# A change to a kernel

A Trainium2 kernel in Tile. Each change is traced through the code before it is run; then its result is given, and at the end why.

## The inputs

From the reference program:

~~~python
D_MODEL = 1024
BATCH = 1
SEQ = 1024
DEPTH = 2
GRID_W = 64
CTX_LEN = 256
CHUNK = 64
ROPE_THETA = 10000.0
RET_HEADS = 4
RET_DH = 64
RET_W = RET_HEADS * RET_DH
GLA_HEADS = 4
GLA_DK = 48
GLA_DV = 96
GLA_KW = GLA_HEADS * GLA_DK
GLA_VW = GLA_HEADS * GLA_DV
GLA_RANK = 16
GLA_TAU = 16.0
RWKV_HEADS = 6
RWKV_DH = 64
RWKV_W = RWKV_HEADS * RWKV_DH
RWKV_W_RANK = 64
RWKV_A_RANK = 64
RWKV_G_RANK = 128
MIX_W = RET_W + GLA_VW + RWKV_W
RET_COLS = (RET_W, RET_W, RET_W, RET_W)
GLA_COLS = (GLA_KW, GLA_KW, GLA_VW, GLA_VW, GLA_RANK, GLA_RANK)
RWKV_COLS = (RWKV_W, RWKV_W, RWKV_W, RWKV_W_RANK, RWKV_W_RANK, RWKV_A_RANK, RWKV_G_RANK)
RET_IN = 4 * RET_W
GLA_IN = 2 * GLA_KW + 2 * GLA_VW + 2 * GLA_RANK
RWKV_IN = 3 * RWKV_W + 2 * RWKV_W_RANK + RWKV_A_RANK + RWKV_G_RANK
IN_W = RET_IN + GLA_IN + RWKV_IN
FFN_HIDDEN = -(-8 * D_MODEL // (3 * 256)) * 256
kernel_name = "hybrid_retnet_gla_rwkv7_prefix_dit_block"
_first_inputs = setup_inputs
~~~

The reference program's inputs, by name, type and shape:

~~~text
x: float32 [1, 1024, 1024]
c: float32 [1, 1024]
ctx: float32 [1, 256, 1024]
c_ctx: float32 [1024]
w_mod: float32 [2, 1024, 6144]
b_mod: float32 [2, 6144]
norm_mix_pre: float32 [2, 1024]
norm_mix_post: float32 [2, 1024]
norm_ffn_pre: float32 [2, 1024]
norm_ffn_post: float32 [2, 1024]
w_in: float32 [2, 1024, 3680]
ret_norm: float32 [2, 256]
gla_wa2_f: float32 [2, 16, 192]
gla_ba_f: float32 [2, 192]
gla_wa2_b: float32 [2, 16, 192]
gla_ba_b: float32 [2, 192]
gla_norm: float32 [2, 96]
rw_conv: float32 [2, 3, 1472]
rw_w0_f: float32 [2, 384]
rw_w2_f: float32 [2, 64, 384]
rw_w0_b: float32 [2, 384]
rw_w2_b: float32 [2, 64, 384]
rw_a0: float32 [2, 384]
rw_a2: float32 [2, 64, 384]
rw_g2: float32 [2, 128, 384]
rw_k_k: float32 [2, 384]
rw_k_a: float32 [2, 384]
rw_r_k: float32 [2, 6, 64]
rw_ln_w: float32 [2, 384]
rw_ln_b: float32 [2, 384]
w_out: float32 [2, 1024, 1024]
w_ffn_gate: float32 [2, 1024, 2816]
w_ffn_up: float32 [2, 1024, 2816]
w_ffn_down: float32 [2, 2816, 1024]
~~~

## The kernel

This version passes the check below. Parts that the changes do not touch are left out, as marked.

~~~python
import numpy as np
import concourse.bass as bass
import concourse.tile as tile
from concourse import mybir
F32 = mybir.dt.float32
F32R = mybir.dt.float32r
BF16 = mybir.dt.bfloat16
I32 = mybir.dt.int32
AF = mybir.ActivationFunctionType
ALU = mybir.AluOpType
AX = mybir.AxisListType
PSUM = bass.MemoryType.PSUM
DRAM = bass.MemoryType.DRAM
D = 1024
KT = 8
CTX = 256
SEQ = 1024
TOK = CTX + SEQ
DEPTH = 2
FFN = 2816
HT = FFN // 128
# ... lines 22 to 24 left out
XB = 1
HG = 500
WR = 1
WM = 2
# ... lines 29 to 34 left out
NB1 = 1
SR = 0
SK = 1
GA = 0
DT = 40
DU = 4
HT_ = 2000
TR = 10
TO = 10
TM = 0
# ... lines 45 to 56 stand in the diff
BLK = [(0, 256), (256, 512), (768, 512)]
PCOL = [0, 257, 769]
VEC = [("norm_mix_pre", 8), ("norm_mix_post", 8), ("norm_ffn_pre", 8), ("norm_ffn_post", 8),
       ("rw_a0", 3), ("rw_k_k", 3), ("rw_k_a", 3), ("rw_r_k", 3), ("rw_ln_w", 3), ("rw_ln_b", 3),
       ("rw_w0_f", 3), ("rw_w0_b", 3), ("b_mod", 48)]
NVEC = sum(k for _, k in VEC)
def rw_where(u):
    ns = [(0, 1), (1, 0)][u // 2] if u < 4 else (u // 2, 11 - u // 2)
# ... lines 65 to 73 left out
def host_constants():
# ... lines 75 to 99 left out
    for li in range(6):
        b = 32 >> li
        for tk in range(64):
            blk = tk // (2 * b)
            mid = blk * 2 * b + b
# ... lines 105 to 149 left out
    ang = np.stack([(p[:, None] * inv[None, :]).astype(f) for p in pos], 1)
    cs = np.stack([np.cos(ang.astype(np.float64)), np.sin(ang.astype(np.float64))], 1).astype(f)
    c["rope"] = np.ascontiguousarray(cs.reshape(8, 128, 2, 2, 16).transpose(1, 0, 2, 3, 4))
    return c
class Kern:
    def __init__(self, nc, tc, I, out):
        self.nc, self.tc, self.I, self.out = nc, tc, I, out
# ... lines 157 to 159 left out
    def nm(self, s):
        self.uid += 1
        return f"{s}_{self.uid}"
    def pool(self, name, side=None, bufs=1, space=None):
        kw = dict(name=self.nm(name), bufs=bufs)
        if space is not None:
            kw["space"] = space
        else:
            kw["side"] = side
        if space != DRAM:
            kw["reuse_waits"] = "tile"
        g = self.tc.tile_pool(**kw)
        p = g.__enter__()
        return g, p
# ... lines 174 to 184 stand in the diff
        return self.psr.tile([128, 512], F32, tag=tag, name=self.nm("r" + tag), bufs=bufs)
# ... lines 186 to 192 stand in the diff
              AF.Tanh: "sigmoid_and_others", AF.Sigmoid: "sigmoid_and_others", AF.Silu: "silu_and_others"}
    def after(self, later, earlier):
        self.tc.add_manual_dep(
            later.ins, earlier.ins.name,
            mybir.DependencyInfo(mybir.DependencyClass.NoSync, mybir.DependencyReason.DATA), reason="table")
    def act(self, out, in_, f, bias=0.0, scale=1.0):
        tb = self.TABLES.get(f)
        if tb is not None and tb != self.table:
            ld = self.nc.scalar.preload_act_table_set(tb)
            for i in self.tabled:
                self.after(ld, i)
            self.table, self.tabled, self.load = tb, [], ld
        if isinstance(bias, str):
            bias = self.bias[bias][: out.shape[0]]
        i = self.nc.scalar.activation(out, in_, f, bias=bias, scale=scale)
        if tb is not None:
# ... lines 209 to 216 stand in the diff
        nc, I = self.nc, self.I
        self.open_psd()
        self.open_psum(3, 2)
        self.gdram, self.dram = self.pool("dram", space=DRAM)
        self.gG, self.G = self.pool("glob", side="left")
        G = self.G
        self.ident = self.t(G, [128, 128], "ident")
# ... lines 224 to 228 left out
        self.bias = {}
        bt = self.t(G, [128, 8], "bias")
        for i, (k, v) in enumerate([("one", 1.0), ("mhalf", -0.5), ("e6", 1e-6), ("e5", 1e-5), ("e645", 64e-5)]):
            nc.vector.memset(bt[:, i:i + 1], v)
            self.bias[k] = bt[:, i:i + 1]
        self.XD = [self.t(self.dram, [128, KT, TOK], f"xd{i}") for i in range(2)]
        self.OPS = [self.t(self.dram, [128, 20, 18, 64], f"ops{i}") for i in range(2)]
        self.GB = [self.t(self.dram, [128, 6, PW], f"gb{i}") for i in range(2)]
        self.LRG = [self.t(self.dram, [32, TOK], f"lrg{i}") for i in range(2)]
        self.QK = [self.t(self.dram, [128, 4, TOK], f"qk{i}") for i in range(2)]
        self.VG = [self.t(self.dram, [TOK, 768], f"vg{i}") for i in range(2)]
        self.UR = [self.t(self.dram, [TOK, 1024], f"ur{i}") for i in range(2)]
        self.KR = [self.t(self.dram, [TOK, 256], f"kr{i}") for i in range(2)]
        self.SR = [self.t(self.dram, [10, 128, 128], f"sr{i}") for i in range(2)]
        self.YT = [self.t(self.dram, [128, KT, TOK], f"yt{i}") for i in range(2)]
# ... lines 244 to 249 stand in the diff
        vt = self.t(self.G, [128, NVEC + 36], f"vt{l}")
        self.dma(vt, self.I["vecs"][l])
        V, o = {}, 0
        for name, k in VEC:
            V[name] = vt[:, o:o + k]
            o += k
        V["taps"] = vt[:, o:o + 36].rearrange("p (k c) -> p k c", c=12)
        omka = self.t(self.G, [128, 3], f"omka{l}")
        self.nc.vector.tensor_scalar(omka, V["rw_k_a"], -1.0, 1.0, op0=ALU.mult, op1=ALU.add)
        V["omka"] = omka
        return V
    def silu_c(self):
        self.sc = self.t(self.G, [128, KT, 2], "silc")
        self.dma(self.sc, self.I["cc"])
        self.act(self.sc, self.sc, AF.Silu)
    def mod(self, l, V, p, parts, bufs):
        nc, I = self.nc, self.I
# ... lines 267 to 269 left out
        for m in parts:
            ps = self.pn()
            for kt in range(KT):
                for hf in range(2):
                    w = self.t(p, [128, 512], "wmod", bufs=bufs)
                    self.dma(w, I["w_mod"][l, 128 * kt:128 * kt + 128, 1024 * m + 512 * hf:1024 * m + 512 * hf + 512])
                    for g in range(2):
                        q = 2 * hf + g
                        self.mm(ps[32 * q:32 * q + 2, 0:256], self.sc[:, kt, :], w[:, 256 * g:256 * g + 256],
                                start=(kt == 0), stop=(kt == KT - 1))
# ... lines 280 to 302 left out
    def rstd(self, x, b, dst, pe=False):
        nc = self.nc
        n = BLK[b][1]
        ps = self.pn()
        if pe:
            for kt in range(KT):
                sq = self.t(self.N, [128, 512], ("nsq", "nacc", "nacc2")[kt % 3], bufs=1)[:, :n]
                self.act(sq, x[:, kt, :], AF.Square)
                self.mm(ps[:, :n], self.ones, sq, start=kt == 0, stop=kt == KT - 1)
        else:
            acc = self.t(self.N, [128, 512], "nacc", bufs=1)[:, :n]
            acc2 = self.t(self.N, [128, 512], "nacc2", bufs=1)[:, :n]
            for kt in range(KT):
                if kt < 2:
                    self.act(acc2 if kt else acc, x[:, kt, :], AF.Square)
                    continue
                sq = self.t(self.N, [128, 512], "nsq", bufs=1)[:, :n]
                self.act(sq, x[:, kt, :], AF.Square)
                if kt % 2 == 0:
                    nc.vector.tensor_tensor(acc, acc, sq, op=ALU.add)
                else:
                    nc.gpsimd.tensor_tensor(acc2, acc2, sq, op=ALU.add)
            nc.vector.tensor_tensor(acc, acc, acc2, op=ALU.add)
            self.mm(ps[:, :n], self.ones, acc)
        self.act(dst, ps[:, :n], AF.Ln, bias="e6", scale=1.0 / D)
        self.act(dst, dst, AF.Exp, scale=-0.5)
    def split_norm(self, x, b, A, B, s, xh, xl, pe=False):
        nc = self.nc
        n = BLK[b][1]
        rs = self.t(self.N, [128, 512], "nrs", bufs=1)[:, :n]
        self.rstd(x, b, rs, pe)
        for kt in range(KT):
            v = self.t(self.N, [128, 512], "nv", bufs=NV)[:, :n]
            (nc.gpsimd if kt % 3 == 2 else nc.vector).tensor_tensor(v, x[:, kt, :], rs, op=ALU.mult)
            self.act(v, v, AF.Identity, bias=B[:, kt, s:s + 1], scale=A[:, kt, s:s + 1])
# ... lines 338 to 347 stand in the diff
        for kt in range(KT):
            v = self.t(self.N, [128, 512], "nv", bufs=NV)[:, :n]
            (nc.gpsimd if kt % 3 == 2 else nc.vector).tensor_tensor(v, f[:, kt, :], rs, op=ALU.mult)
            nc.vector.scalar_tensor_tensor(f[:, kt, :], v, gp[:, kt, s:s + 1], xo[:, kt, :], op0=ALU.mult, op1=ALU.add)
            if kt % 4 == 3:
                o = t0 + xdst.shape[2] - TOK
                self.dma(xdst[:, kt - 3:kt + 1, o:o + n], f[:, kt - 3:kt + 1, :])
    def xn_tiles(self, blocks):
        xh, xl = {}, {}
        for b in blocks:
            A = self.A2 if b == 2 else self.A01
            xh[b] = self.t(A, [128, KT, BLK[b][1]], f"xh{b}", F32R)
            xl[b] = self.t(A, [128, KT, BLK[b][1]], f"xl{b}", F32R)
        return xh, xl
    def weights(self, p, segs, width):
        nc = self.nc
        nk = 4 if width == 256 else KT
        bufs = 3 if width == 256 else 2
        wh, wl = ([self.t(p, [128, nk, width], f"{x}{width}", F32R, bufs=bufs) for _ in range(KT // nk)] for x in ("whi", "wlo"))
        kr = 4 if width == 256 else KT
        for h in range(width // 128):
            parts = [(max(o, 128 * h), min(o + s.shape[1], 128 * h + 128), o, s) for o, s in segs]
            parts = [x for x in parts if x[0] < x[1]]
            w = slice(128 * h, 128 * h + 128)
            for k0 in range(0, KT, kr):
                raw = self.t(p, [128, kr, 128], "wraw", bufs=2)
                if sum(b - a for a, b, _, _ in parts) < 128:
                    nc.gpsimd.memset(raw, 0.0)
                for a, b, o, s in parts:
                    self.dma(raw[:, :, a - 128 * h:b - 128 * h],
                             s[128 * k0:128 * (k0 + kr), a - o:b - o].rearrange("(k p) c -> p k c", p=128))
                for k in range(k0, k0 + kr, nk):
                    r, i = raw[:, k - k0:k - k0 + nk], k // nk
                    nc.scalar.copy(wh[i][:, :, w], r)
                    nc.gpsimd.tensor_tensor(wl[i][:, :, w], r, wh[i][:, :, w].bitcast(F32), op=ALU.subtract)
        return tuple([x[k // nk][:, k % nk, :] for k in range(KT)] for x in (wh, wl))
    def evac(self, o, ps):
        (self.nc.vector.tensor_copy if EV else self.nc.scalar.copy)(o, ps)
    def dense_cm(self, ps, wh, wl, xh, xl, c0=0):
        for kt in range(KT):
            a, c = wh[kt][:, c0:c0 + 128], wl[kt][:, c0:c0 + 128]
            self.mm(ps, a, xh[:, kt, :], start=(kt == 0), stop=False)
            self.mm(ps, a, xl[:, kt, :], start=False, stop=False)
            self.mm(ps, c, xh[:, kt, :], start=False, stop=(kt == KT - 1))
    def dense_tm(self, ps, wh, wl, xh, xl):
        for kt in range(KT):
# ... lines 394 to 396 left out
    def rwkv_in(self, l, V, W1, xh, xl, ctx_out):
        nc, I = self.nc, self.I
# ... lines 399 to 402 left out
        for tag, n, bufs in (("u", PW + 2, 2), ("keep", PW + 1, 1), ("c", PW, 4), ("tt", PW, 3), ("lgst", 512, 1), ("vt", 512, 1)):
# ... lines 404 to 422 left out
        def col(ct, wh, wl, c0, full, rows=128):
# ... lines 424 to 473 left out
        for j in range(3):
            for d in range(2):
                sg = self.t(p, [128, PW], "tt", bufs=3)
# ... lines 477 to 567 left out
        self.nc.vector.tensor_tensor(o, ps, m.unsqueeze(1).to_broadcast([m.shape[0], 3, 64]), op=ALU.mult)
# ... lines 569 to 574 left out
        for c0, c1, o in ((0, 4, 0), (4, 20, pcol(2))):
# ... lines 576 to 578 left out
    def rw_load(self, l, P, X, u):
        half = float(np.exp(-0.5))
        lo = 15 - X.shape[2]
        src = self.OPS[l]
# ... lines 583 to 599 left out
    def rw_inverses(self, l, p):
        nc = self.nc
        P = self.rw_P(p)
        for u in range(20):
            bi, w = u // 4, slice(6 * (u % 4), 6 * (u % 4) + 6)
            X = self.t(p, [128, PW], "a", bufs=AB)[:, 0:1152].rearrange("p (d i x) -> p d i x", d=2, x=64)
            ops = self.rw_load(l, P, X, u)
            T = self.t(p, [128, PW], "a", bufs=AB)
            M = T[:, 0:768].rearrange("p (d j x) -> p d j x", d=2, j=3)
            A = T[:, 768:1152].rearrange("p (h x) -> p h x", h=6)
# ... lines 610 to 624 left out
    def rw_inverse(self, l, bi):
# ... lines 626 to 633 left out
        for u in range(30, 0, -1):
            w = 31 - u
            tmp = self.t(p, [96, 256], "itmp")
            t3 = tmp[:, 0:u * w].rearrange("q (s t) -> q s t", t=w)
# ... lines 638 to 643 left out
        for g, src, col in ((0, L3, 0), (1, L3, 32), (2, LT3, 0), (3, LT3, 32), (0, LT3, 64), (3, L3, 64)):
            self.dma(self.XE[bi][32 * g:32 * g + 32, :, col:col + 32].rearrange("s q t -> q s t"), src[24 * g:24 * g + 24])
    def silu(self, p, o, x):
        nc = self.nc
        e = self.t(p, [128, 512 if x.shape[1] > 256 else 256], "silu", bufs=1)[:, :x.shape[1]]
        nc.vector.tensor_scalar(e, x, -80.0, None, op0=ALU.max)
        self.act(e, e, AF.Exp, scale=-1.0)
        self.act(e, e, AF.Ln, bias="one")
        self.act(e, e, AF.Exp, scale=-1.0)
        nc.vector.tensor_tensor(o, x, e, op=ALU.mult)
    def gla_in(self, l, W1, xh, xl, ctx_out):
        nc, I = self.nc, self.I
# ... lines 656 to 696 left out
        nc, I = self.nc, self.I
# ... lines 698 to 712 left out
    def ret(self, l, ctx_out, p):
        nc, I = self.nc, self.I
# ... lines 715 to 730 left out
        def rot(dst, src, n):
            x = src.rearrange("p (h a b f) -> p h a b f", h=4, a=2, b=2)
            o = dst.rearrange("p (h a b f) -> p h a b f", h=4, a=2, b=2)
            t1 = self.t(p, [128, 256], "rt1", bufs=2)
            t2 = self.t(p, [128, 256], "rt2", bufs=2)
            u1 = t1.rearrange("p (h a b f) -> p h a b f", h=4, a=2, b=2)
            u2 = t2.rearrange("p (h a b f) -> p h a b f", h=4, a=2, b=2)
# ... lines 738 to 779 left out
        S = [None]
        B = {}
# ... lines 782 to 875 left out
        nc, I = self.nc, self.I
# ... lines 877 to 887 left out
        self.act(e, e, AF.Exp, scale=-1.0)
        self.act(e, e, AF.Ln, bias="one")
        nc.vector.scalar_tensor_tensor(z, ps, 0.0, e, op0=ALU.min, op1=ALU.subtract)
# ... lines 891 to 915 left out
    def gla_state(self, l, p, C, d, n, bank, nb=2):
# ... lines 917 to 922 left out
        ps = bank()
        self.mm(ps[:, 0:256], lr[32 * d:32 * d + 17, :], C["wa2"][32 * d:32 * d + 17, :])
        la = self.gla_logsig(p, ps[:, 0:256])
        ps = bank()
# ... lines 927 to 932 left out
    def gla_back(self, l, p):
        C = self.gla_consts(l, p, 1)
        def bank():
            return self.pd()
# ... lines 937 to 950 left out
    def gla(self, l, ctx_out, p):
        nc, I = self.nc, self.I
# ... lines 953 to 970 left out
        S = [None, 0]
        B = {}
        def update(dcol, khT, v, r, bank):
            new = Sf[S[1]]
            self.gla_upd(new, S[0], dcol, khT, v, r, bank)
            S[0] = new
            S[1] ^= 1
# ... lines 978 to 1041 left out
        def back(n):
# ... lines 1043 to 1072 left out
            sg = vg[:, 384:768]
# ... lines 1074 to 1084 left out
        first = 0 if ctx_out else 2
# ... lines 1086 to 1105 left out
    def rwkv(self, l, V, ctx_out):
# ... lines 1107 to 1113 left out
        S = [None]
        NB = 2
        D = range(2)
        heads, masked, where = self.rw_heads, self.rw_masked, rw_where
        def pre(u):
            out = ctx_out or u >= 4
            lo = 0 if out else 3
            X = self.t(p, [128, 2, 15, 64], "X", bufs=XB)[:, :, lo:15]
# ... lines 1122 to 1139 left out
            W = self.t(p, [128, 6, 32], "Wc")
# ... lines 1141 to 1187 left out
        def step(u, B):
            old = S[0]
            AR, SA, SR, BKT, SAV, PC, XE = (B[x] for x in ("AR", "SA", "SR", "BKT", "SAV", "PC", "XE"))
            T = [slice(64 * d, 64 * d + 64) for d in D]
            O = [slice(64 - 64 * d, 128 - 64 * d) for d in D]
            pa = self.pr("a", 1)
# ... lines 1194 to 1209 left out
            if u < 19:
# ... lines 1211 to 1216 left out
                pb = self.pr("b", 1)
# ... lines 1218 to 1257 left out
    def rwkv_out(self, l, V, ctx_out, p):
        nc = self.nc
        for n in ([0, 1] if ctx_out else []) + [5, 6, 4, 7, 3, 8, 2, 9]:
            c0 = pcol(n)
            gb = self.t(p, [128, 2, 3, 128], "fgb")
            self.dma(gb, self.GB[l].rearrange("p (a j) t -> p a j t", a=2)[:, :, :, c0:c0 + 128])
# ... lines 1264 to 1268 left out
            nc.gpsimd.tensor_tensor(o, ox[:, 0], ox[:, 1], op=ALU.add)
            mu = self.t(p, [128, 6], "fmu", bufs=2)
            nc.vector.tensor_reduce(mu, ov, axis=AX.X, op=ALU.add)
            nc.vector.tensor_scalar(mu, mu, 1.0 / 64, None, op0=ALU.mult)
            nc.vector.tensor_tensor(ov, ov, mu.unsqueeze(2).to_broadcast([128, 6, 64]), op=ALU.subtract)
# ... lines 1274 to 1276 left out
            nc.vector.tensor_reduce(va, sq.rearrange("p (h x) -> p h x", h=6), axis=AX.X, op=ALU.add)
            self.act(va, va, AF.Ln, bias="e645", scale=1.0 / 64)
            self.act(va, va, AF.Exp, scale=-0.5)
            nc.vector.tensor_tensor(ov, ov, va.unsqueeze(2).to_broadcast([128, 6, 64]), op=ALU.mult)
            ps = self.pn()
# ... lines 1282 to 1284 left out
            for j in range(3):
                if OF & 32:
                    self.act(y[:, j], ps[:, 128 * j:128 * j + 128], AF.Copy, scale=V["rw_ln_w"][:, j:j + 1])
                    continue
                nc.vector.scalar_tensor_tensor(y[:, j], ps[:, 128 * j:128 * j + 128], V["rw_ln_w"][:, j:j + 1], gb[:, 1, j],
                                               op0=ALU.mult, op1=ALU.add)
            if OF & 32:
                nc.gpsimd.tensor_tensor(y, y, gb[:, 1], op=ALU.add)
# ... lines 1293 to 1302 stand in the diff
                nc.scalar.copy(yh[:, kt, :], f[:, kt, :])
# ... lines 1304 to 1382 stand in the diff
                if not last:
                    h, lo = self.xn_tiles([b])
# ... lines 1385 to 1397 stand in the diff
        A1 = self.mod_gain(l, V, 1, "norm_mix_pre", True)
        B1 = self.modT[l][:, 0:8, :]
        return A1, B1
    def run(self):
        self.setup()
        self.silu_c()
        self.gA01, self.A01 = self.pool("A01", side="right")
        self.gA2, self.A2 = self.pool("A2", side="right")
        self.gN, self.N = self.pool("N", side="left")
        gF, F = self.pool("F", side="left")
        g0, p0 = self.pool("p0", side="left")
        f = self.f_tiles(F, range(3))
        for b in range(3):
            if b == 1:
                self.V = [self.vectors(i) for i in range(DEPTH)]
                self.mod(0, self.V[0], p0, [0, 1], MB)
            self.dma(f[b], self.I["xt"][:, :, BLK[b][0]:BLK[b][0] + BLK[b][1]])
        A1, B1 = self.layer_vecs(0)
        xh, xl = self.xn_tiles(range(3))
        for b in range(3):
            self.split_norm(f[b], b, A1, B1, 1 if b == 0 else 0, xh[b], xl[b], True)
        g0.__exit__(None, None, None)
        gF.__exit__(None, None, None)
        self.gN.__exit__(None, None, None)
        for l in range(DEPTH):
            V = self.V[l]
            ctx_out = l < DEPTH - 1
            self.a, self.o = ("left", "right") if l % 2 else ("right", "left")
            gW1, W1 = self.pool("W1", side=self.a)
            self.rwkv_in(l, V, W1, xh, xl, ctx_out)
            self.gpsum.__exit__(None, None, None)
            gpsr, self.psr = self.pool("psr", space=PSUM)
# ... lines 1430 to 1455 left out
            self.grw.__exit__(None, None, None)
            gpsr.__exit__(None, None, None)
            self.banks = (0, 0, 1)
            gpsr, self.psr = self.pool("psr", space=PSUM)
            gf, pf = self.pool("rwout", side=self.o)
            gX, X = self.pool("X", side=self.o)
            rt = self.ret(l, ctx_out, X)
            ro = self.rwkv_out(l, V, ctx_out, pf)
            todo = [(l, m) for m in (2, 3, 4, 5)] + ([(1, 0), (1, 1)] if ctx_out else [])
# ... lines 1465 to 1470 left out
            for k in range(10):
                run(chain(gi, ri), DU)
                with self.tc.high_priority(offset=HT_):
                    if k < TR:
                        next(rt)
                    if k < TO:
                        next(ro, None)
            for _ in chain(gi, ri):
                pass
            ggb.__exit__(None, None, None)
            gst.__exit__(None, None, None)
            self.ginv.__exit__(None, None, None)
            gW1.__exit__(None, None, None)
            self.gA2.__exit__(None, None, None)
            self.gA01.__exit__(None, None, None)
            gpsr.__exit__(None, None, None)
            self.gpsd.__exit__(None, None, None)
# ... lines 1488 to 1495 stand in the diff
                next(gla)
                for _ in range(NR):
                    next(rt, None)
                next(ro, None)
                mods(1)
            for g in (rt, ro):
                for _ in g:
                    pass
            mods(9)
            gpsr.__exit__(None, None, None)
            gpsr, self.psr = self.pool("psr", space=PSUM)
# ... lines 1507 to 1554 stand in the diff
    named["cc"] = np.ascontiguousarray(cc.reshape(2, KT, 128).transpose(2, 1, 0))
    vecs = np.zeros((DEPTH, NVEC + 36, 128), np.float32)
    o = 0
    for n, k in VEC:
        vecs[:, o:o + k] = inputs[n].reshape(DEPTH, k, 128)
        o += k
    taps = vecs[:, o:].reshape(DEPTH, 3, 12, 128)
    cv = inputs["rw_conv"]
    taps[:, :, 3:] = cv[:, :, :1152].reshape(DEPTH, 3, 9, 128)
# ... lines 1564 to 1566 left out
    gwa = np.zeros((DEPTH, 49, 4, 64), np.float32)
    for d in range(2):
        gwa[:, 32 * d:32 * d + 16, :, :48] = inputs["gla_wa2_" + "fb"[d]].reshape(DEPTH, 16, 4, 48)
        gwa[:, 32 * d + 16, :, :48] = inputs["gla_ba_" + "fb"[d]].reshape(DEPTH, 4, 48)
    named["gwa"] = gwa.reshape(DEPTH, 49, 256)
    named["vecs"] = np.ascontiguousarray(vecs.transpose(0, 2, 1))
    return named
def kernel(**inputs):
# ... lines 1575 to 1577 left out
    arrays, I = {}, {}
    named = lay_out(inputs)
    named.update(host_constants())
    for name, a in named.items():
        arrays[f"in_{name}"] = a
        I[name] = nc.dram_tensor(f"in_{name}", a.shape, mybir.dt.from_np(a.dtype), kind="ExternalInput").ap()
    out = nc.dram_tensor("out_x", (128, KT, SEQ), F32, kind="ExternalOutput").ap()
# ... lines 1585 to 1588 left out
~~~

## The check

Each version is built for the chip and then run in the instruction-level simulator with its race detector on. The run must end, and the outputs must be finite and agree with the reference within bounds. A version can fail by a data race, a semaphore race, a deadlock, NaN or inf, wrong values, a read of memory that it has not written, or a refusal by the build. The simulator fills memory that was never written with NaN and refuses most reads of bytes that still belong to an earlier tile. Tile gives a tile its slot at its first write; tiles of one tag take their slots in the order in which the code first writes them, while other ready work may be reordered; a deadlock over slots is found when the kernel is built. The race detector takes semaphore waits and drains, with what follows from them, as order. Queue order serves between TensorE's matmuls and transposes, except in the row-tile case below; on another engine it does not order a compute instruction's write after an earlier compute instruction's read, whatever the distance. It also counts as data races, when nothing orders them, two engines on one PSUM bank and 32-partition quadrant, reads included; two matmuls from different row tiles of one tiling mode into one bank and quadrant; and two Pool instructions in which different Q7 cores both read or both write the same 16 partitions, the cores being counted from each operand's start partition. A wait on an engine's compute instruction covers its earlier compute instructions. Most reads of SBUF or PSUM bytes last written under another tensor's name are refused, padding included.

## Change 1, to the kernel above

~~~diff
--- before.py
+++ after.py
@@ -45,12 +45,14 @@
 MO = 1
 XZ = 0
 C2 = 1
-NV = 4
+NV = 2
 PA = 7
 NR = 2
 AB = 5
 HP = 5000,4500,4500
 N1, N2 = 2,20
+NS = 4
+J1 = 2
 GLA0 = 1024
 RW0 = 2208
 PW = TOK + 1
@@ -174,11 +176,11 @@
     def t(self, p, shape, tag, dt=F32, bufs=1):
         return p.tile(shape, dt, tag=tag, name=self.nm(tag), bufs=bufs)
     def pd(self):
-        return self.psd.tile([128, 512], F32, tag="d", name=self.nm("pd"), bufs=3)
+        return self.psd.tile([128, 512], F32, tag="d", name=self.nm("pd"), bufs=self.nd)
     def pm(self):
         return self.psum.tile([128, 512], F32, tag="m", name=self.nm("pm"), bufs=self.banks[1])
     def pn(self):
-        return (self.psr if self.banks[2] == NB1 else self.psum).tile([128, 512], F32, tag="n", name=self.nm("pn"), bufs=self.banks[2])
+        return (self.psum if self.banks[1] else self.psr).tile([128, 512], F32, tag="n", name=self.nm("pn"), bufs=self.banks[2])
     def pt(self, tag, bufs):
         return self.psum.tile([128, 512], F32, tag=tag, name=self.nm("p" + tag), bufs=bufs)
     def pr(self, tag, bufs):
@@ -186,7 +188,8 @@
     def open_psum(self, *banks):
         self.banks = (0, *banks)
         self.gpsum, self.psum = self.pool("psum", space=PSUM)
-    def open_psd(self):
+    def open_psd(self, nd=3):
+        self.nd = nd
         self.gpsd, self.psd = self.pool("psd", space=PSUM)
         self.pd()
     TABLES = {AF.Exp: "natural_log_exp_and_others", AF.Ln: "natural_log_exp_and_others",
@@ -209,8 +212,8 @@
             self.after(i, self.load)
             self.tabled.append(i)
         return i
-    def mm(self, out, l, r, start=True, stop=True):
-        return self.nc.tensor.matmul(out, l, r, start=start, stop=stop)
+    def mm(self, out, l, r, start=True, stop=True, skip=False):
+        return self.nc.tensor.matmul(out, l, r, start=start, stop=stop, skip_group_check=skip)
     def dma(self, out, in_):
         return self.nc.sync.dma_start(out=out, in_=in_)
     def setup(self):
@@ -244,6 +247,7 @@
         self.SB = [self.t(self.dram, [20, 128, 192], f"sb{i}") for i in range(2)]
         self.AF = [[self.t(self.dram, [128, 24, 64], f"af{i}{b}") for b in range(5)] for i in range(2)]
         self.XE = [self.t(self.dram, [128, 24, 96], f"xe{b}") for b in range(5)]
+        self.H = [self.t(self.dram, [128, HT, TOK], f"h{i}") for i in range(2)]
         self.VT = [self.t(self.dram, [TOK, 384], f"vt{i}") for i in range(2)]
         self.OT = [self.t(self.dram, [2, 10, 128, 384], f"ot{i}") for i in range(2)]
     def vectors(self, l):
@@ -338,10 +342,17 @@
             nc.vector.tensor_copy(xh[:, kt, :], v)
             e = nc.gpsimd if kt % 2 else nc.vector
             e.tensor_tensor(xl[:, kt, :], v, xh[:, kt, :].bitcast(F32), op=ALU.subtract)
-    def resid(self, f, b, gp, s, xsrc, xdst, pe=False):
+    def norm_here(self, x, b, A, B, s):
+        n = BLK[b][1]
+        rs = self.t(self.N, [128, 512], "nrs", bufs=1)[:, :n]
+        self.rstd(x, b, rs)
+        for kt in range(KT):
+            (self.nc.gpsimd if kt % 3 == 2 else self.nc.vector).tensor_tensor(x[:, kt, :], x[:, kt, :], rs, op=ALU.mult)
+            self.act(x[:, kt, :], x[:, kt, :], AF.Identity, bias=B[:, kt, s:s + 1], scale=A[:, kt, s:s + 1])
+    def resid(self, f, b, gp, s, xsrc, xdst, pe=False, px=None):
         nc = self.nc
         t0, n = BLK[b]
-        xo = self.t(self.A2 if b == 2 else self.A01, [128, KT, n], f"xl{b}")
+        xo = self.t(px or (self.A2 if b == 2 else self.A01), [128, KT, n], f"xl{b}")
         self.dma(xo, xsrc[:, :, t0:t0 + n])
         rs = self.t(self.N, [128, 512], "nrs", bufs=1)[:, :n]
         self.rstd(f, b, rs, pe)
@@ -1293,10 +1304,10 @@
             nc.gpsimd.tensor_tensor(y, y, gb[:, 0], op=ALU.mult)
             self.dma(self.YT[l][:, 5:8, 128 * n:128 * n + 128], y)
             yield
-    def y_load(self, l, b, f):
+    def y_load(self, l, b, f, p):
         nc = self.nc
-        yh, yl = (x[b] for x in self.xn_tiles([b]))
         t0, n = BLK[b]
+        yh, yl = (self.t(p, [128, KT, n], f"y{x}{b}", F32R) for x in "hl")
         for k0, k1 in ((0, 2), (5, 8), (2, 5)):
             self.dma(f[:, k0:k1, :], self.YT[l][:, k0:k1, t0:t0 + n])
             for kt in range(k0, k1):
@@ -1304,79 +1315,260 @@
                 (nc.gpsimd if kt % 2 else nc.vector).tensor_tensor(
                     yl[:, kt, :], f[:, kt, :], yh[:, kt, :].bitcast(F32), op=ALU.subtract)
         return yh, yl
-    def w_out(self, l, p, bs, f, bank):
-        y = {b: self.y_load(l, b, f[b]) for b in bs}
-        for m in range(KT):
-            w = self.weights(p, [(0, self.I["w_out"][l][:, 128 * m:128 * m + 128])], 128)
-            for b in bs:
-                ps = bank()[:, :BLK[b][1]]
-                self.dense_cm(ps, *w, *y[b])
-                self.nc.scalar.copy(f[b][:, m, :], ps)
+    def raw(self, p, src):
+        r = self.t(p, [128, 2048], "raw", bufs=2)
+        self.dma(r, src)
+        return r
+    def slot(self, p, src, e):
+        hi = self.t(p, [128, 512], "shi", F32R, bufs=NS)
+        lo = self.t(p, [128, 512], "slo", F32R, bufs=NS)
+        self.nc.scalar.copy(hi, src)
+        e.tensor_tensor(lo, src, hi.bitcast(F32), op=ALU.subtract)
+        return hi, lo
+    def mm3(self, ps, w, c0, xh, xl, start, stop, skip=False):
+        a, c = w[0][:, c0:c0 + 128], w[1][:, c0:c0 + 128]
+        self.mm(ps, a, xh, start, False, skip)
+        self.mm(ps, a, xl, False, False, skip)
+        self.mm(ps, c, xh, False, stop, skip)
+    def w_out(self, l, p, bs, f, bank, py):
+        y = {b: self.y_load(l, b, f[b], py) for b in bs}
+        for m2 in range(KT // 2):
+            raw = self.raw(p, self.I["wo"][l, m2])
+            for m in range(2):
+                w = [self.slot(p, raw[:, 1024 * m + 512 * k:1024 * m + 512 * k + 512], self.nc.gpsimd) for k in range(2)]
+                for b in bs:
+                    ps = bank()[:, :BLK[b][1]]
+                    for kt in range(KT):
+                        self.mm3(ps, w[kt // 4], 128 * (kt % 4), y[b][0][:, kt, :], y[b][1][:, kt, :], kt == 0, kt == KT - 1)
+                    self.nc.scalar.copy(f[b][:, 2 * m2 + m, :], ps)
             yield
     def f_tiles(self, p, bs):
         return {b: self.t(p, [128, KT, BLK[b][1]], f"f{b}") for b in bs}
-    def out_ffn(self, l, passes, f, mid, xh, xl, gp2, A1n, B1n):
+    PRODUCTS = ("11", "S2", "S3", "S1", "12", "22", "S4")
+    def operands(self, xc, p, T):
+        nc = self.nc
+        v, g = nc.vector, nc.gpsimd
+        n = xc["11"][0].shape[2]
+        def split(name, kt, src, e):
+            h, lo = xc[name]
+            nc.scalar.copy(h[:, kt, :], src)
+            e.tensor_tensor(lo[:, kt, :], src, h[:, kt, :].bitcast(F32), op=ALU.subtract)
+        for kt in range(4):
+            split("11", kt, T[0][:, kt, :], g if kt % 2 else v)
+        for kt in range(4):
+            a11, a12, a21, a22 = T[0][:, kt, :], T[0][:, kt + 4, :], T[1][:, kt, :], T[1][:, kt + 4, :]
+            s1, s2, s3 = (self.t(self.N, [128, 512], x, bufs=1)[:, :n] for x in ("nsq", "nacc", "nacc2"))
+            v.tensor_tensor(s1, a21, a22, op=ALU.add)
+            v.tensor_tensor(s2, s1, a11, op=ALU.subtract)
+            v.tensor_tensor(s3, a11, a21, op=ALU.subtract)
+            v.tensor_tensor(a21, a12, s2, op=ALU.subtract)
+            for i, (name, src) in enumerate((("S2", s2), ("S3", s3), ("S1", s1), ("12", a12))):
+                split(name, kt, src, g if i % 3 == 2 else v)
+    def operands_late(self, xc, T):
+        for i, name in enumerate(("22", "S4")):
+            h, lo = xc[name]
+            for kt in range(4):
+                x = T[1][:, kt + 4 - 4 * i, :]
+                self.nc.scalar.copy(h[:, kt, :], x)
+                self.nc.vector.tensor_tensor(lo[:, kt, :], x, h[:, kt, :].bitcast(F32), op=ALU.subtract)
+    def xc_tiles(self, p, names, n, i):
+        return {x: tuple(self.t(p, [128, 4, n], f"{x}{k}{i}", F32R) for k in "hl") for x in names}
+    def quad(self, W, S, raw, xcs, out):
+        nc = self.nc
+        v, g = nc.vector, nc.gpsimd
+        ng, n = len(xcs), xcs[0]["11"][0].shape[2]
+        B = raw.rearrange("p (k c x) -> p k c x", k=2, c=2)
+        o = out.rearrange("p c (g t x) -> p c t g x", g=ng, t=2)
+        def diff(a, b):
+            t = self.t(W, [128, 512], "tw", bufs=3)
+            v.tensor_tensor(t, a, b, op=ALU.subtract)
+            return t
+        def prod(bank, name, src, e, first=True):
+            w = self.slot(W, src, e)
+            for i, xc in enumerate(xcs):
+                h, lo = xc[name]
+                for kt in range(4):
+                    self.mm3(bank[:, i * n:i * n + n], w, 128 * kt, h[:, kt, :], lo[:, kt, :],
+                             first and i == 0 and kt == 0, i == ng - 1 and kt == 3, not first)
+        def u(tag):
+            return self.t(S, [128, ng * n], tag, bufs=2)
+        def r(x):
+            return x.rearrange("p (g x) -> p g x", g=ng)
+        pa, pb, pc, pd = (self.pd()[:, :ng * n] for _ in range(4))
+        prod(pa, "11", B[:, 0, 0], g)
+        s1 = u("s1")
+        nc.scalar.copy(s1, pa)
+        t1 = diff(B[:, 0, 1], B[:, 0, 0])
+        t2 = diff(B[:, 1, 1], t1)
+        prod(pb, "S2", t2, v)
+        u2 = u("u2")
+        v.tensor_tensor(u2, pb, s1, op=ALU.add)
+        t3 = diff(B[:, 1, 1], B[:, 0, 1])
+        prod(pc, "S3", t3, v)
+        u3 = u("u3")
+        v.tensor_tensor(u3, pc, u2, op=ALU.add)
+        prod(pd, "S1", t1, v)
+        v.tensor_tensor(o[:, 1, 1], r(pd), r(u3), op=ALU.add)
+        prod(pa, "12", B[:, 1, 0], g, False)
+        nc.scalar.copy(o[:, 0, 0], r(pa))
+        t4 = diff(B[:, 1, 0], t2)
+        prod(pc, "22", t4, v, False)
+        v.tensor_tensor(o[:, 0, 1], r(pc), r(u2), op=ALU.add)
+        prod(pd, "S4", B[:, 1, 1], g, False)
+        v.tensor_tensor(o[:, 1, 0], r(pd), r(u2), op=ALU.add)
+    def gate(self, S, g, n):
+        nc = self.nc
+        e = self.t(S, [128, 2, n], "e")
+        nc.vector.tensor_scalar(e, g, -80.0, None, op0=ALU.max)
+        self.act(e, e, AF.Exp, scale=-1.0)
+        self.act(e, e, AF.Ln, bias="one")
+        self.act(e, e, AF.Exp, scale=-1.0)
+        nc.vector.tensor_tensor(g, g, e, op=ALU.mult)
+    def hidden(self, l, W, S, j, xcs, t0):
+        n = len(xcs) * 2 * xcs[0]["11"][0].shape[2]
+        o = []
+        for i in range(2):
+            raw = self.raw(W, self.I["wgu"][l, j, i])
+            x = self.t(S, [128, 2, n], "gu"[i])
+            self.quad(W, S, raw, xcs, x)
+            if i == 0:
+                self.gate(S, x, n)
+            o.append(x)
+        self.nc.vector.tensor_tensor(o[1], o[1], o[0], op=ALU.mult)
+        self.dma(self.H[l][:, 2 * j:2 * j + 2, t0:t0 + n], o[1])
+    def hidden_plain(self, l, W, S, j, xh, xl, b):
+        nc = self.nc
+        t0, n = BLK[b]
+        g = self.t(S, [128, 2, n], "g0")
+        h = self.t(S, [128, 2, n], "u0")
+        for i in range(2):
+            raw = self.raw(W, self.I["wgu"][l, j, i])
+            for c in range(2):
+                ps = self.pd()[:, :n]
+                for k in range(2):
+                    w = self.slot(W, raw[:, 1024 * k + 512 * c:1024 * k + 512 * c + 512], nc.gpsimd)
+                    for kt in range(4):
+                        self.mm3(ps, w, 128 * kt, xh[:, 4 * k + kt, :], xl[:, 4 * k + kt, :], k == 0 and kt == 0, k == 1 and kt == 3)
+                if i == 0:
+                    nc.scalar.copy(g[:, c, :], ps)
+                else:
+                    nc.vector.tensor_tensor(h[:, c, :], ps, g[:, c, :], op=ALU.mult)
+            if i == 0:
+                self.gate(S, g, n)
+        self.dma(self.H[l][:, 2 * j:2 * j + 2, t0:t0 + n], h)
+    def ffn(self, l, f, gp1, A2, B2, gp2, A1n, B1n):
         nc, I = self.nc, self.I
+        last = l == DEPTH - 1
+        xsrc = self.XD[0] if l else I["xt"]
+        gW, W = self.pool("W", side=self.a)
+        gY, Y = self.pool("Y", side=self.o)
+        wo = self.w_out(l, W, [2], f, self.pd, Y)
+        def res(b, px):
+            self.resid(f[b], b, gp1, 1 if b == 0 else 0, xsrc, self.XD[1], px=px)
+        def norm(b):
+            self.norm_here(f[b], b, A2, B2, 1 if b == 0 else 0)
+        def over(*gs):
+            for g in gs:
+                g.__exit__(None, None, None)
+        if not last:
+            gXO, XO = self.pool("XO", side=self.a)
+            next(wo)
+            res(0, XO)
+            for _ in wo:
+                pass
+            over(gY)
+            res(1, XO)
+            res(2, XO)
+            over(gXO)
+            gX, X = self.pool("XC", side=self.a)
+            xc = self.xc_tiles(X, self.PRODUCTS[:5], 512, 0)
+            g0, p0 = self.pool("X0", side=self.a)
+            norm(0)
+            xh0, xl0 = (self.t(p0, [128, KT, 256], x, F32R) for x in ("xh0", "xl0"))
+            for kt in range(KT):
+                nc.vector.tensor_copy(xh0[:, kt, :], f[0][:, kt, :])
+                nc.gpsimd.tensor_tensor(xl0[:, kt, :], f[0][:, kt, :], xh0[:, kt, :].bitcast(F32), op=ALU.subtract)
+            T = [f[1], f[2]]
+            for j in range(HT // 2):
+                self.hidden_plain(l, W, p0, j, xh0, xl0, 0)
+                if j == 1:
+                    norm(1)
+                if j == 3:
+                    norm(2)
+                if j == 6:
+                    self.operands(xc, X, T)
+            over(g0)
+            gX1, X1 = self.pool("XC1", side=self.a)
+            xc.update(self.xc_tiles(X1, self.PRODUCTS[5:], 512, 0))
+            self.operands_late(xc, T)
+            over(self.gF2, self.gF01, self.gN)
+            gS, S = self.pool("S", side=self.o)
+            for j in range(HT // 2):
+                self.hidden(l, W, S, j, [xc], 256)
+            over(gS, gX1, gX)
+        else:
+            gX, X = {}, {}
+            xc = []
+            for b in (1, 2):
+                gXO, XO = self.pool("XO", side=self.a)
+                if b == 1:
+                    next(wo)
+                res(b, XO)
+                over(gXO)
+                norm(b)
+                gX[b], X[b] = self.pool("XC", side=self.a)
+                xc.append(self.xc_tiles(X[b], self.PRODUCTS, 256, b))
+                T = [f[b][:, :, 256 * k:256 * k + 256] for k in range(2)]
+                self.operands(xc[-1], X[b], T)
+                self.operands_late(xc[-1], T)
+                if b == 1:
+                    for _ in wo:
+                        pass
+                    over(gY, self.gF01)
+                    gS, S = self.pool("S", side=self.o)
+                    for j in range(J1):
+                        self.hidden(l, W, S, j, xc[:1], 256)
+            over(gS, self.gF2, self.gN)
+            gS, S = self.pool("S", side=self.o)
+            for j in range(J1, HT // 2):
+                self.hidden(l, W, S, j, xc, 256)
+            for j in range(J1):
+                self.hidden(l, W, S, j, xc[1:], 768)
+            over(gS, gX[2], gX[1])
+        self.gA01, self.A01 = self.pool("A01", side=self.o)
+        self.gA2, self.A2 = self.pool("A2", side=self.o)
+        self.gF01, self.F01 = self.pool("F01", side=self.a)
         self.gF2, self.F2 = self.pool("F2", side=self.a)
-        gW, W = self.pool("W3", side=self.a)
-        last = l == DEPTH - 1
-        f.update(self.f_tiles(self.F2, [2]))
-        wo = self.w_out(l, W, [2], f, self.pd)
-        for _ in range(WM):
-            next(wo)
-        if WM:
-            mid(1)
-        for _ in wo:
-            pass
-        for b in passes[1][::MO]:
-            mid(b)
+        self.gN, self.N = self.pool("N", side=self.a)
+        gD, Dp = self.pool("D", side=self.a)
         nh, nl = {}, {}
-        for bs in passes:
+        for bs in [(1,), (2,) if last else (0, 2)]:
             facc = {b: self.f_tiles(self.F2 if b == 2 else self.F01, [b])[b] for b in bs}
             for pr in range(HT // 2):
+                raw = self.raw(W, I["wd"][l, pr])
                 hh, hl = {}, {}
-                for q in range(2):
-                    ht = 2 * pr + q
-                    hh[q] = {b: self.t(W, [128, BLK[b][1]], f"hh{q}{b // 2}", F32R) for b in bs}
-                    hl[q] = {b: self.t(W, [128, BLK[b][1]], f"hl{q}{b // 2}", F32R) for b in bs}
-                    wg = self.weights(W, [(0, I["w_ffn_gate"][l][:, 128 * ht:128 * ht + 128])], 128)
-                    wu = self.weights(W, [(0, I["w_ffn_up"][l][:, 128 * ht:128 * ht + 128])], 128)
-                    for b in bs:
-                        n = BLK[b][1]
-                        pg = self.pd()
-                        self.dense_cm(pg[:, :n], *wg, xh[b], xl[b])
-                        sg = self.t(W, [128, 512], "sg", bufs=2)[:, :n]
-                        self.silu(W, sg, pg[:, :n])
-                        pu = self.pd()
-                        self.dense_cm(pu[:, :n], *wu, xh[b], xl[b])
-                        nc.vector.tensor_tensor(sg, sg, pu[:, :n], op=ALU.mult)
-                        nc.scalar.copy(hh[q][b], sg)
-                        nc.vector.tensor_tensor(hl[q][b], sg, hh[q][b].bitcast(F32), op=ALU.subtract)
-                wd = []
-                for q in range(2):
-                    ht = 2 * pr + q
-                    dh = self.t(W, [128, 1024], "dh", F32R, bufs=2)
-                    dl = self.t(W, [128, 1024], "dl", F32R, bufs=2)
-                    for h in range(2):
-                        w = slice(512 * h, 512 * h + 512)
-                        raw = self.t(W, [128, 512], "draw")
-                        self.dma(raw, I["w_ffn_down"][l][128 * ht:128 * ht + 128, w])
-                        nc.scalar.copy(dh[:, w], raw)
-                        nc.gpsimd.tensor_tensor(dl[:, w], raw, dh[:, w].bitcast(F32), op=ALU.subtract)
-                    wd.append((dh, dl))
                 for b in bs:
-                    n = BLK[b][1]
-                    for m in range(KT):
-                        ps = self.pm()
-                        for q in range(2):
-                            a, c = wd[q][0][:, 128 * m:128 * m + 128], wd[q][1][:, 128 * m:128 * m + 128]
-                            self.mm(ps[:, :n], a, hh[q][b], start=(q == 0), stop=False)
-                            self.mm(ps[:, :n], a, hl[q][b], start=False, stop=False)
-                            self.mm(ps[:, :n], c, hh[q][b], start=False, stop=(q == 1))
-                        if pr == 0:
-                            nc.scalar.copy(facc[b][:, m, :], ps[:, :n])
-                        else:
-                            nc.vector.tensor_tensor(facc[b][:, m, :], ps[:, :n], facc[b][:, m, :], op=ALU.add)
+                    t0, n = BLK[b]
+                    h = self.t(Dp, [128, 2, 512], "h")[:, :, :n]
+                    self.dma(h, self.H[l][:, 2 * pr:2 * pr + 2, t0:t0 + n])
+                    k, bufs = (0, 1) if b == 0 else (1, 2)
+                    hh[b] = self.t(Dp, [128, 2, n], f"hh{k}", F32R, bufs=bufs)
+                    hl[b] = self.t(Dp, [128, 2, n], f"hl{k}", F32R, bufs=bufs)
+                    nc.scalar.copy(hh[b], h)
+                    nc.vector.tensor_tensor(hl[b], h, hh[b].bitcast(F32), op=ALU.subtract)
+                for half in range(2):
+                    w = [self.slot(W, raw[:, 1024 * q + 512 * half:1024 * q + 512 * half + 512], nc.gpsimd) for q in range(2)]
+                    for m4 in range(4):
+                        m = 4 * half + m4
+                        for b in bs:
+                            n = BLK[b][1]
+                            ps = self.pm()[:, :n]
+                            for q in range(2):
+                                self.mm3(ps, w[q], 128 * m4, hh[b][:, q, :], hl[b][:, q, :], q == 0, q == 1)
+                            if pr == 0:
+                                nc.scalar.copy(facc[b][:, m, :], ps)
+                            else:
+                                nc.vector.tensor_tensor(facc[b][:, m, :], ps, facc[b][:, m, :], op=ALU.add)
             for b in bs:
                 s = 1 if b == 0 else 0
                 self.resid(facc[b], b, gp2, s, self.XD[1], self.out if last else self.XD[0], b != 1)
@@ -1385,13 +1577,13 @@
                     nh.update(h)
                     nl.update(lo)
                     self.split_norm(facc[b], b, A1n, B1n, s, nh[b], nl[b], b != 1)
-        gW.__exit__(None, None, None)
-        self.gF2.__exit__(None, None, None)
-        self.gN.__exit__(None, None, None)
-        self.gF01.__exit__(None, None, None)
+        over(gD, self.gN, self.gF2, self.gF01, gW)
         if last:
-            self.gA2.__exit__(None, None, None)
-            self.gA01.__exit__(None, None, None)
+            over(self.gA2, self.gA01)
+        else:
+            over(self.gpsum, self.gpsd)
+            self.open_psd()
+            self.open_psum(3, 2)
         return nh, nl
     def layer_vecs(self, l):
         V = self.V[l]
@@ -1488,8 +1680,6 @@
             self.open_psum(0, 1)
             gpsr, self.psr = self.pool("psr", space=PSUM)
             gm, pmod = self.pool("pmod", side=self.o)
-            self.gF01, self.F01 = self.pool("F01", side=self.a)
-            self.gN, self.N = self.pool("N", side=self.a)
             gl, pg = self.pool("gla", side=self.a)
             gla = self.gla(l, ctx_out, pg)
             for k in range(PA):
@@ -1507,48 +1697,53 @@
             gm.__exit__(None, None, None)
             gX.__exit__(None, None, None)
             gf.__exit__(None, None, None)
-            self.gA01, self.A01 = self.pool("A01", side=self.o)
+            self.gN, self.N = self.pool("N", side=self.o)
+            if not ctx_out:
+                self.gF2, self.F2 = self.pool("F2", side=self.o)
+                f2 = self.f_tiles(self.F2, [2])
+            self.gF01, self.F01 = self.pool("F01", side=self.o)
+            gY, Y = self.pool("Y", side=self.o)
             gWo, Wo = self.pool("Wo", side=self.o)
             bs = (1, 0) if ctx_out else (1,)
             f = self.f_tiles(self.F01, bs)
             gp1 = self.mod_gain(l, V, 2, "norm_mix_post", False)
             A2 = self.mod_gain(l, V, 4, "norm_ffn_pre", True)
             B2 = self.modT[l][:, 24:32, :]
-            wo = self.w_out(l, Wo, bs, f, lambda: self.pr('w', 2))
-            xh, xl = {}, {}
-            def mid(b):
-                s = 1 if b == 0 else 0
-                self.resid(f[b], b, gp1, s, self.XD[0] if l else self.I["xt"], self.XD[1])
-                h, lo = self.xn_tiles([b])
-                xh.update(h)
-                xl.update(lo)
-                self.split_norm(f[b], b, A2, B2, s, xh[b], xl[b])
+            wo = self.w_out(l, Wo, bs, f, lambda: self.pr('w', 2), Y)
             for _ in range(10 - PA):
                 next(gla)
                 for _ in range(WR):
                     next(wo, None)
             for _ in wo:
                 pass
-            if not WM:
-                mid(1)
             gWo.__exit__(None, None, None)
+            gY.__exit__(None, None, None)
+            if ctx_out:
+                self.gF2, self.F2 = self.pool("F2", side=self.o)
+                f2 = self.f_tiles(self.F2, [2])
+            f.update(f2)
             gl.__exit__(None, None, None)
-            self.gA2, self.A2 = self.pool("A2", side=self.o)
             gpsr.__exit__(None, None, None)
             self.gpsum.__exit__(None, None, None)
-            self.open_psd()
-            self.open_psum(3, 2)
+            self.open_psd(4)
+            self.open_psum(3, 1)
             gp2 = self.mod_gain(l, V, 5, "norm_ffn_post", False)
             A1n, B1n = self.layer_vecs(l + 1) if ctx_out else (None, None)
-            xh, xl = self.out_ffn(l, [(1,), (0, 2) if ctx_out else (2,)], f, mid, xh, xl, gp2, A1n, B1n)
+            xh, xl = self.ffn(l, f, gp1, A2, B2, gp2, A1n, B1n)
         self.gG.__exit__(None, None, None)
         self.gdram.__exit__(None, None, None)
         self.gpsum.__exit__(None, None, None)
         self.gpsd.__exit__(None, None, None)
 _INS = ["w_mod", "w_in", "ret_norm", "gla_norm", "rw_w2_f", "rw_w2_b",
-        "rw_a2", "rw_g2", "w_out", "w_ffn_gate", "w_ffn_up", "w_ffn_down"]
+        "rw_a2", "rw_g2"]
 def lay_out(inputs):
     named = {n: np.ascontiguousarray(inputs[n]) for n in _INS}
+    gu = np.stack([inputs["w_ffn_gate"], inputs["w_ffn_up"]], 1).reshape(DEPTH, 2, 2, 4, 128, HT // 2, 2, 128)
+    named["wgu"] = np.ascontiguousarray(gu.transpose(0, 5, 1, 4, 2, 6, 3, 7)).reshape(DEPTH, HT // 2, 2, 128, 2048)
+    named["wd"] = np.ascontiguousarray(inputs["w_ffn_down"].reshape(DEPTH, HT // 2, 2, 128, D).transpose(0, 1, 3, 2, 4)).reshape(
+        DEPTH, HT // 2, 128, 2048)
+    named["wo"] = np.ascontiguousarray(inputs["w_out"].reshape(DEPTH, KT, 128, 4, 2, 128).transpose(0, 3, 2, 4, 1, 5)).reshape(
+        DEPTH, 4, 128, 2048)
     x = np.concatenate([inputs["ctx"][0], inputs["x"][0]], 0)
     named["xt"] = np.ascontiguousarray(x.reshape(TOK, KT, 128).transpose(2, 1, 0))
     cc = np.stack([inputs["c"][0], inputs["c_ctx"]], 0)
~~~

### Trace

1. Hunks in order.
 - Constants: `NV` 4 to 2, new `NS=4`, `J1=2`.
 - `pd` takes `bufs=self.nd`. `pn` picks its pool by `banks[1]`. `open_psd(nd)` is new.
 - `mm` gains `skip_group_check`. A DRAM tensor `H` of [128, 22, 1280] per layer is added.
 - `norm_here` works in place; `resid` gets `px`.
 - `y_load` and `w_out` take a Y pool; tags `raw`(2), `shi`/`slo`(4) are new.
 - `operands`, `operands_late`, `quad`, `gate`, `hidden`, `hidden_plain` and `ffn` replace `out_ffn`: seven block products, H through DRAM, then the down projection.
 - `run` reorders N, F2, F01, Y, Wo. `lay_out` adds `wgu`, `wd`, `wo` and drops three raw inputs.

2. Weight layouts. `gu` has axes (l, gu, k, kt, p, j, c, x); `transpose(0, 5, 1, 4, 2, 6, 3, 7)` gives (l, j, gu, p, k, c, kt, x), so a row holds 2·2·4·128 = 2048. `B[:, k, c]` is then 512 columns, with kt at `128 * kt`. `wd` becomes (l, j, p, q, 1024), matching `raw[:, 1024 * q + 512 * half...]`. `wo` becomes (l, m2, p, m, kt, x), matching `w[kt // 4]`, `128 * (kt % 4)`. All three agree with their readers.

3. Is the seven-product algebra right? Take A[t,k] = `a11,a12,a21,a22` and B[k,c].
 - `operands` gives S1 = a21+a22, S2 = S1−a11, S3 = a11−a21, and writes S4 = a12−S2 over a21.
 - `quad` gives t1 = B12−B11, t2 = B22−t1, t3 = B22−B12, t4 = B21−t2.
 - u2 = a11B11 + S2t2 and u3 = u2 + S3t3. `o[:, 1, 1]` = S1t1 + u3, which is C22.
 - pa accumulates a12B21 on a11B11: C11. pc holds S3t3 + a22t4, plus u2: C21. pd holds S1t1 + S4B22, plus u2: C12.
 Indices are (c, t), so `o[:, 0, 1]` is c=0, t=1 = C21. Correct. `operands_late` reads `T[1][:, kt + 4]` for "22" and `T[1][:, kt]` for "S4", the overwritten block. No step between overwrites either one.

4. PSUM bits in `prod`. With ng=1, the first matmul has start, the next eleven accumulate. The second use (`first=False`) never starts, so it adds to bits still set in its own bank. Other starts are in other banks, and the Trainium skill's PSUM page says `first_mm` clears only its own bank and quadrants. With ng=2, n=256: start occurs at i=0, kt=0 and clears the whole bank's bits; i=1's first matmul, without start, finds columns 256:512 clear and overwrites. Columns are disjoint, so neither half is damaged. Would the group check object to i=1 under `skip=False`? The stop is placed at i=1, kt=3, so a check kept per bank sees one start and one stop. The checker's granularity is not printed, which leaves a small risk.

5. Does pa's second use overwrite before s1 is copied? `nc.scalar.copy(s1, pa)` reads the same tile that `prod(pa, "12", ...)` writes later, so the dependency is visible. The same holds for pc read into `u3` and pd read into `o[:, 1, 1]`. No engine shares a bank unordered.

6. Slots. Four pd tiles use four slots: pa, pb, pc, pd are first written in that order. `tw` has 3: t4 takes a slot that t1 or t3 has left, and their readers, t2, `prod(pc, "S3", t3, v)` and `prod(pd, "S1", t1, v)`, precede it. The next t1 takes a slot that t1 or t2 has left, t2 being last read by t4. `slot` holds one or two of four pairs. `raw` has 2 and one is live. `nsq`, `nacc`, `nacc2` are each rewritten per kt after readers already issued. No cycle appears.

7. PSUM totals and `pn`. At `open_psd(4)`, `open_psum(3, 1)`: 4+3+1 = 8 banks, and `banks[1]`=3 sends pn to psum. With (0,0,1) it goes to psr, as before. Layer 0's end closes both and reopens 3+3+2 = 8.

8. Pool nesting, layer 0 (a=right, o=left). Left: N, F01, Y, Wo; Wo and Y close; F2, Y; Y closes; F2, F01, N close; S. Right: W, XO closes, XC, X0 closes, XC1, closed in reverse. Then A01, A2 left and F01, F2, N, D right; closed D, N, F2, F01, W. Layer 1: right N, F2, F01, Y; `over(gY, self.gF01)`, S, then `over(gS, self.gF2, self.gN)`. Left W, XO closes, XC, XO closes, XC. All are last-in first-out.

9. Space in layer 0 with XC1 open, in bytes: N 6·2048 = 12288; F 40960; W: raw 16384, shi 8192, slo 8192, tw 6144 = 38912; XC 5·16384 = 81920; XC1 32768. Sum 206848 (202 KiB), plus G. The limit is about 208 KiB = 212992, leaving 6144. The old `out_ffn` held A 81920, F01 24576, F2 16384, N 16384 and W3 65536 = 204800 plus the same G. Growth is 2048. Visible G: ident 512, vt 2·560, two modT near 384 each, gains near 512, small ones: about 3 KiB, ones included. Lines 224 to 228 are left out, so the sum cannot be closed exactly, but it appears to fit.

10. Other peaks: layer 1 with two XC sets: 38+112 left, N 12 + F2 16 + S 18 right = 196 KiB. Down pass, layer 0: A 80 + F 40 + N 12 + D 24 + W 38 = 194. During gla at layer 0: 12+24+48+32 = 116 against 24+16+48+24 = 112 before, a 4 KiB growth beside a gla pool whose size is left out.

11. H coverage. Layer 0: `hidden_plain` writes tokens 0:256 and `hidden` 256:1280, for j=0..10. Layer 1: j=0,1 write 256:768 then 768:1280; j=2..10 write 256:1280, ordered (g t x) as g·512+t·256, which equals token order. The down pass reads 2pr:2pr+2, pr=0..10. Block 0 is read only in layer 0. Every byte is written first, under the name h.

12. Moved reads. `y_load` still first runs after the eighth gla step, for blocks 1 and 0 as before; block 2 waits until gla is finished. In `w_out`, f is staging, then overwritten per m; the split reads are of the same tile. `norm_here` overwrites f while `resid`'s DMA to XD[1] reads it, a tracked write-after-read. `self.N` opens later, but the printed mod, gla and rwkv_out lines do not use it.

13. Operands. Each DVE sum has at most one PSUM input (`pb, s1`; `pc, u2`). Pool works only on SBUF and starts at partition 0. Every F32R tile that the change adds is filled by a copy or subtract into that dtype. `gate` clamps at −80, so exp(80) stays finite.

14. Weighing: no certain fault was found. The riskiest new access is the accumulation into pa, pc and pd after they were read; it closes on `prod(bank, ..., first=False)` reusing the same tile with its bits still set. The remaining doubts are the 6144 bytes left for G, the gla-time growth, and the group check at ng=2. The forecast is a pass.

Verdict before the run: it passes the check (chance of passing: 79 in 100).

### Result

The version passed the check. It also gave the right result on a Trainium2 chip.

## Why change 1 passed

A near version was refused by the build:

~~~text
ValueError: Not enough space for pool "psr_4776" with 10 kb per partition, max_allocated=0 in MemoryType.PSUM. There was 4 banks left
  Pool allocated at kernel.py:174
  line 1779, in kernel: Kern(nc, tc, I, out).run()
  line 1731, in run: self.gG.__exit__(None, None, None)
~~~

From that version to this one (the hunks that bear on the fault; 7 others are left out):

~~~diff
--- before.py
+++ after.py
@@ -1583,4 +1581,8 @@
         if last:
             over(self.gA2, self.gA01)
+        else:
+            over(self.gpsum, self.gpsd)
+            self.open_psd()
+            self.open_psum(3, 2)
         return nh, nl
     def layer_vecs(self, l):
~~~

The easiest break is a PSUM count carried across layers. The change opens `self.open_psd(4)` before `ffn`, so the d tag holds four 2 KiB banks. At the top of the next layer, after `rwkv_in`, `run` closes only `self.gpsum` and opens a `psr` pool while `psd` stays open. In that window 8 - 4 = 4 banks are left. The near version's message gives exactly this: `psr` wanted "10 kb per partition", five banks, and "There was 4 banks left". The message does not name the line that opened that pool, so placing it at the layer 1 open is likely rather than printed.

The passing version adds, for a non-last layer, `over(self.gpsum, self.gpsd)`, then `self.open_psd()` and `self.open_psum(3, 2)`. `psd` falls back to three banks, 3 + 3 + 2 = 8 holds through `rwkv_in`, and after `gpsum` closes 8 - 3 = 5 banks are free, what `psr` needs. The last layer needs no such restore because no `psr` follows it.

The deciding rule is the eight banks of 2 KiB per partition on the PSUM page, applied by the build's message. The seven other hunks between the two versions are left out here, so nothing printed ties them to this message, and no run isolates them.

The trace in hindsight. The forecast was right. Step 7 came nearest: it noted that layer 0's end "closes both and reopens 3+3+2 = 8", but it never counted the window where only `psd` and `psr` are open, and step 14 ranked the reuse of pa, pc and pd as riskiest.

Step 1: "drops three raw inputs"; `_INS` loses four: `w_out`, `w_ffn_gate`, `w_ffn_up`, `w_ffn_down`.

The pass settles the doubts over G, the gla-time growth and the group check at ng=2. Steps 9 and 10 rested on left-out allocations; step 4 on an unprinted checker granularity.

To carry over. When a change gives a PSUM pool that outlives its phase more banks, count the free banks at every later pool opened while it is still open, including the next layer's, and look for the line that restores the old count.
